# A change to a kernel

A Trainium2 kernel in raw Bass. Each change is traced through the code before it is run; then its result is given, and at the end why.

## The inputs

From the reference program:

~~~python
D_MODEL = 1024
BATCH = 1
SEQ = 512
DEPTH = 1
CTX_LEN = 256
GRID_W = 64
D_SSD = 1024
SSD_HEAD_DIM = 64
SSD_HEADS = D_SSD // SSD_HEAD_DIM
SSD_GROUPS = 4
SSD_HPG = SSD_HEADS // SSD_GROUPS
SSD_STATE = 128
SSD_CONV = 5
SSD_CHUNK = 128
D_CONV = 1024
SC_WIDTH = 3
D_MIX = D_SSD + D_CONV
XBC_DIM = D_SSD + 2 * SSD_GROUPS * SSD_STATE
IN_COLS = D_SSD + XBC_DIM + 2 * SSD_HEADS + 3 * D_CONV
PEER_HEADS = 8
PEER_N_KEYS = 128
PEER_N_EXPERTS = PEER_N_KEYS * PEER_N_KEYS
PEER_TOPK = 16
PEER_QUERY_DIM = 256
PEER_HALF = PEER_QUERY_DIM // 2
PEER_BLOCK = 128
N_MOD = 6
EPS = 1e-6
kernel_name = "hymba_ssd_shortconv_peer_prefix_block"
_drawn_inputs = setup_inputs
def setup_inputs(seed: int = 0) -> dict:
    key = jax.random.key(seed)
    ks = jax.random.split(key, 24)
    nrm = lambda k, shape, s: jax.random.normal(k, shape, jnp.float32) * s
    gain = lambda k, n: 1.0 + nrm(k, (DEPTH, n), 0.05)
    u = jax.random.uniform(ks[10], (DEPTH, 2, SSD_HEADS), jnp.float32)
    dt0 = jnp.exp(u * (np.log(0.1) - np.log(0.001)) + np.log(0.001)).astype(jnp.float32)
    dt_bias = dt0 + jnp.log(-jnp.expm1(-dt0))
    a_log = jnp.log(jax.random.uniform(ks[11], (DEPTH, 2, SSD_HEADS), jnp.float32, 1.0, 16.0))
    return {
        'x': nrm(ks[0], (BATCH, SEQ, D_MODEL), 1.0),
        'c': nrm(ks[1], (BATCH, D_MODEL), 1.0),
        'ctx': nrm(ks[2], (BATCH, CTX_LEN, D_MODEL), 1.0),
        'c_ctx': nrm(ks[3], (D_MODEL,), 1.0),
        'w_ada': nrm(ks[4], (DEPTH, D_MODEL, N_MOD * D_MODEL), 0.5 * D_MODEL ** -0.5),
        'b_ada': nrm(ks[5], (DEPTH, N_MOD * D_MODEL), 0.02),
        'g_pre_mix': gain(ks[6], D_MODEL),
        'g_post_mix': gain(ks[7], D_MODEL),
        'g_pre_ffn': gain(ks[8], D_MODEL),
        'g_post_ffn': gain(ks[9], D_MODEL),
        'w_in': nrm(ks[12], (DEPTH, D_MODEL, IN_COLS), D_MODEL ** -0.5),
        'ssd_conv_w': nrm(ks[13], (DEPTH, SSD_CONV, XBC_DIM), SSD_CONV ** -0.5),
        'ssd_conv_b': nrm(ks[14], (DEPTH, XBC_DIM), 0.02),
        'ssd_dt_bias': dt_bias,
        'ssd_a_log': a_log,
        'ssd_d': 1.0 + nrm(ks[15], (DEPTH, SSD_HEADS), 0.1),
        'ssd_norm_g': gain(ks[16], D_SSD),
        'sc_conv_w': nrm(ks[17], (DEPTH, SC_WIDTH, D_CONV), SC_WIDTH ** -0.5),
        'sc_norm_g': gain(ks[18], D_CONV),
        'w_out': nrm(ks[19], (DEPTH, D_MIX, D_MODEL), D_MIX ** -0.5),
        'peer_w_q': nrm(ks[20], (DEPTH, D_MODEL, PEER_HEADS * PEER_QUERY_DIM), D_MODEL ** -0.5),
        'peer_keys': nrm(ks[21], (DEPTH, PEER_HEADS, 2, PEER_N_KEYS, PEER_HALF), PEER_HALF ** -0.5),
        'peer_u': nrm(ks[22], (DEPTH, PEER_N_EXPERTS, D_MODEL), D_MODEL ** -0.5),
        'peer_v': nrm(ks[23], (DEPTH, PEER_N_EXPERTS, D_MODEL), D_MODEL ** -0.5),
    }
def setup_inputs(seed=0):
    import zlib
    import numpy as np
    out = dict(_drawn_inputs(seed))
    spreads = {}
    factors = {'g_post_ffn': 3.797}
    for name, (base, spread) in spreads.items():
        noise = np.random.default_rng([zlib.crc32(name.encode()), seed]).standard_normal(out[name].shape)
        drawn = base * np.exp(spread * noise) if base else spread * noise
        out[name] = __import__('jax').numpy.asarray(drawn.astype(out[name].dtype))
    for name, factor in factors.items():
        out[name] = (out[name] * factor).astype(out[name].dtype)
    return out
~~~

## The kernel

This version passes the check below. Parts that the changes do not touch are left out, as marked.

~~~python
from contextlib import ExitStack
import concourse.bass as bass
from concourse import mybir
F32 = mybir.dt.float32
U32 = mybir.dt.uint32
ALU = mybir.AluOpType
ACT = mybir.ActivationFunctionType
AX = mybir.AxisListType.X
P = 128
EPS = 1e-6
KB = 256
CONV_K, SC_K = 5, 3
# ... lines 13 to 16 left out
def build(nc, x, c, ctx_in, c_ctx, w_ada, b_ada, g_pre_mix, g_post_mix, g_pre_ffn, g_post_ffn, w_in,
          conv_w, conv_b, dt_bias, a_log, d_skip, ssd_norm_g, sc_conv_w, sc_norm_g, w_out, w_q, keys,
          u_tab, v_tab, out):
    SEQ, D = x.shape[1], x.shape[2]
    CTX = ctx_in.shape[1]
    KD = D // P
    LT, CT = SEQ // P, CTX // P
    NT = LT + CT
    HEADS = dt_bias.shape[2]
    XBC = conv_w.shape[2]
    NXB = XBC // P
    NX = D // P
    NG = (NXB - NX) // 2
    HPG = HEADS // NG
    HD = D // HEADS
# ... lines 32 to 39 left out
    WCOL = 256
    WRING = 4
    plan = ["rowsA", "rowsB"] + [("ada1", g) for g in range(4)] + ["ada1T"]
    plan += [("hT", m, h) for m in range(NT) for h in range(2)]
    for ct in range(NXB):
# ... lines 45 to 50 stand in the diff
    plan.append("acs")
    fwd = [("f", m) for m in range(LT, NT)] + [("f", m) for m in range(LT - 1)]
# ... lines 53 to 68 stand in the diff
        SCHED.append(("step", k))
        if k + 2 < len(steps):
            SCHED.append(("x", k + 2))
    for m in range(LT):
        SCHED += [("cb", m), ("r", (m, 0))]
        if m:
            SCHED.append(("out", (m - 1, 1)))
        for g in range(NG):
# ... lines 77 to 82 left out
            SCHED.append(("y", (m, g)))
        SCHED += [("off", m), ("diag", (m, 1))]
        add_proj()
        SCHED.append(("out", (m, 0)))
# ... lines 87 to 104 stand in the diff
            plan += [(nm, n, h) for nm in ("of", "ob") for h in range(2)]
    plan.append("scsum")
    plan += [("row", r, h) for r in range(4) for h in range(2)]
    plan += [("yT", m, h) for m in range(LT) for h in range(2)]
# ... lines 109 to 121 left out
    with ExitStack() as stack:
        def sb(name, shape, dt=F32):
            return stack.enter_context(nc.sbuf_tensor(name, shape, dt))
        def sem(name):
            return stack.enter_context(nc.semaphore(name))
        arena = sb("arena", [P, 196 * KB])
        def at(kib, *dims):
            n = 1
            for d in dims:
                n *= d
            lo = int(kib * KB)
            v = arena[:, lo:lo + n]
            if len(dims) == 1:
                return v
            names = "abcd"[:len(dims)]
            return v.rearrange(f"p ({' '.join(names)}) -> p {' '.join(names)}", **dict(zip(names, dims)))
        wring = at(0, WRING, KD, WCOL)
        hTl, hTc = at(32, KD, SEQ), at(48, KD, CTX)
        xbl = at(56, NXB, SEQ)
        xbc_c = at(88, NCTX, CTX)
        zs = at(100, LT, D)
        scT = at(116, NX, SEQ)
        xin = at(164, NT, D)
        junk = at(100, NT, D)
        Bt = at(152, NT, NG * P)
        xs = at(164, NT, D)
        hf = at(56, LT, D)
        hb = at(132, LT, D)
        gcs, gcv, cv = at(88, 2, SEQ), at(92, 2, SEQ), at(96, 2, SEQ)
# ... lines 151 to 159 stand in the diff
        mix = [mixes[:, (m + 2) % LT] for m in range(LT)]
        sBt = at(152, 2, 512)
        ROW_GT1, ROW_GT2, ROW_SC2, ROW_SH2 = range(4)
# ... lines 163 to 178 left out
        NDG = 4
        diag = at(146, NDG, P)
        ident, upper, lower, ones = (sb(n, [P, P]) for n in ("ident", "upper", "lower", "ones"))
        colA, colB = sb("colA", [P, P]), sb("colB", [P, P])
        rowA, rowB = at(132, P), at(133, P)
        A_CW, A_CB, A_NG, A_SG, A_C = 0, 80, 96, 104, 112
        B_SW, B_GPM, B_GQM, B_GPF, B_GQF, B_BA = 0, 24, 32, 40, 48, 56
        nB = 104
# ... lines 187 to 193 stand in the diff
        SM = [P, 2, NT, HEADS]
        adec, acs = sb("adec", SM), sb("acs", SM)
        dts, eacs, edec, wst = sb("dts", SM), sb("eacs", SM), sb("edec", SM), sb("wst", SM)
# ... lines 197 to 200 left out
        epsc, modr = sb("epsc", [P, 1]), sb("modr", [P, 4 * KD])
        yacc, yoff = at(152, D), at(156, D)
        cbm = at(160, 2, NG, P)
# ... lines 204 to 218 left out
        full = [sem(f"bank{i}_full") for i in range(NBANK)]
        free = [sem(f"bank{i}_free") for i in range(NBANK)]
        s_rows, s_vec, s_x = sem("vector_rows_loaded"), sem("row_vectors_loaded"), sem("tokens_loaded")
        s_w = [sem(f"weights{i}_loaded") for i in range(WRING)]
        s_wused = sem("ada_weights_used")
        s_wq = [sem(f"query_weights{i}_loaded") for i in range(4)]
# ... lines 225 to 238 stand in the diff
        s_xss, s_xr, s_h2 = sem("x1_squares"), sem("x1_root"), sem("h2_ready")
        s_scur, s_cv, s_ge = sem("scores_staged"), sem("candidates_ranked"), sem("gate_exp")
        s_pick, s_eid = sem("experts_picked"), sem("expert_ids_ready")
        s_gsl = [sem(f"row{i}_landed") for i in range(NGS)]
        s_used, s_gelu = sem("row_used"), sem("gelu_ready")
        s_wexp, s_diag, s_peused = sem("weights_ready"), sem("diagonal_ready"), sem("row_multiplied")
        s_fss, s_froot, s_fin, s_out = sem("out_squares"), sem("out_root"), sem("out_ready"), sem("out_stored")
        s_dve, s_gate, s_pgate = sem("dve_step"), sem("dve_wait_passed"), sem("pool_wait_passed")
# ... lines 247 to 251 left out
        def claim(name):
            u = unit[name]
            if u >= NBANK:
                nc.tensor.wait_ge(free[u % NBANK], u // NBANK)
            return bank[u % NBANK]
        def filled(ins, name):
            ins.then_inc(full[unit[name] % NBANK], 1)
        def release(ins, name):
            ins.then_inc(free[unit[name] % NBANK], 1)
        def await_read(eng, name):
            u = unit[name]
            eng.wait_ge(free[u % NBANK], u // NBANK + 1)
        def await_filled(eng, name):
            u = unit[name]
            eng.wait_ge(full[u % NBANK], u // NBANK + 1)
        def await_bank(eng, name):
            await_filled(eng, name)
            return bank_of(name)
        loads, users = [], []
        def add_load(w, off, j, user):
            loads.append((w, off, j))
            users.append(user)
        N_ADA1, N_ADA2 = 2 * D // WCOL, 4 * D // WCOL
# ... lines 275 to 277 left out
        for n in range(XBC // WCOL):
            ct = 2 * n + 1
            add_load(w_in[0], O_XBC, n, ("xc" if ct < NCTX else "xl", ct))
        z_0 = len(loads)
        for n in range(D // WCOL):
# ... lines 283 to 293 stand in the diff
        for tp in range(2):
            for n in range(D // WCOL):
                for part in range(2):
# ... lines 297 to 302 left out
        def _(sp):
# ... lines 304 to 309 left out
            rB = [(B_SW, sc_conv_w[0].rearrange("k (c p) -> (k c) p", p=P)),
# ... lines 311 to 313 left out
                  (B_GQF, g_post_ffn.rearrange("a (c p) -> (a c) p", p=P)),
                  (B_BA, b_ada.rearrange("a (c p) -> (a c) p", p=P))]
            for dst, srcs in ((rowA, rA), (rowB, rB)):
# ... lines 317 to 325 stand in the diff
                        sp.wait_ge(s_wused, user)
                    else:
                        await_filled(sp, user)
                src = w[:, off + j * WCOL:off + (j + 1) * WCOL].rearrange("(k p) n -> p k n", p=P)
                sp.dma_start(wring[:, n % WRING], src).then_inc(s_w[n % WRING], 16)
            await_filled(sp, ("wo", 3, 1, 1))
            for n in range(WRING, 2 * WRING):
                src = w_q[0][:, n * WCOL:(n + 1) * WCOL].rearrange("(k p) n -> p k n", p=P)
                sp.dma_start(wqs[n], src).then_inc(s_wq[n - WRING], 16)
        @block.gpsimd
        def _(pool):
            nc.gpsimd.memset(ident[:], 0.0).then_inc(s_cst2, 1)
            nc.gpsimd.memset(upper[:], 1.0).then_inc(s_cst2, 1)
            nc.gpsimd.memset(lower[:], 1.0).then_inc(s_cst2, 1)
            nc.gpsimd.memset(ones[:], 1.0).then_inc(s_cst2, 1)
            nc.gpsimd.iota(iota_i[:], pattern=[[1, TOP]], base=0, channel_multiplier=0).then_inc(s_cst2, 1)
            pool.wait_ge(s_cst2, 5)
            nc.gpsimd.affine_select(out=ident[:], in_=ident[:], compare_op=ALU.not_equal, fill=1.0, base=0,
                                    pattern=[[-1, P]], channel_multiplier=1).then_inc(s_const, 1)
            nc.gpsimd.affine_select(out=upper[:], in_=upper[:], compare_op=ALU.is_ge, fill=0.0, base=0,
                                    pattern=[[1, P]], channel_multiplier=-1).then_inc(s_const, 1)
# ... lines 347 to 352 stand in the diff
                    nc.gpsimd.tensor_tensor(sqacc, scT[:, 0], scT[:, 0], ALU.mult).then_inc(s_sqa, 1)
                else:
                    if ct >= 2:
                        pool.wait_ge(s_sqa, ct)
                    nc.gpsimd.tensor_tensor(sq, scT[:, ct], scT[:, ct], ALU.mult).then_inc(s_sq, 1)
# ... lines 358 to 384 stand in the diff
                            adec[:, d, m, g * HPG:(g + 1) * HPG].unsqueeze(2).to_broadcast([P, HPG, P]),
                            ALU.mult).then_inc(s_atri, 1)
                    if waiting is not None:
                        squares(waiting)
                        waiting = None
                elif kind == "proj" and projs[n][0] == "gb":
# ... lines 391 to 397 stand in the diff
            pool.dma_start(kraw, keys[0].rearrange("h q n d -> n (h q) d")).then_inc(s_keys, 16)
            await_filled(pool, ("wo", 3, 1, 1))
            await_filled(pool, ("kT", NQ // 4 - 1))
            def tile(t, first):
                if not first:
                    pool.wait_ge(s_eid, t + PH)
                    nc.gpsimd.sem_inc(s_pgate, 1)
                for half, tab in enumerate((u_tab[0], v_tab[0])):
                    for k in range(NE):
                        n = half * NE + k
                        if first and n < NE and n % TOP == 0:
                            pool.wait_ge(s_eid, n // TOP + 1)
                            nc.gpsimd.sem_inc(s_pgate, 1)
                        if not (first and n < NGS):
# ... lines 412 to 422 left out
                            nc.gpsimd.sem_inc(s_pgate, 1)
# ... lines 424 to 430 left out
        def _(pe):
            mm, tr = nc.tensor.matmul, nc.tensor.transpose
            def weights(n):
                pe.wait_ge(s_w[n % WRING], 16 * (n // WRING + 1))
                return wring[:, n % WRING]
# ... lines 436 to 439 left out
            def ada(name, first, lhs, rows_):
                ps = claim(name)
                for i in range(2):
                    w = weights(first + i)
                    for k in range(KD):
                        last = mm(ps[0:rows_, i * WCOL:(i + 1) * WCOL], lhs(k), w[:, k, :],
                                  start=(k == 0), stop=(k == KD - 1))
                    if i == 0:
                        last.then_inc(s_wused, 1)
                filled(last, name)
            pe.wait_ge(s_cs, 1)
# ... lines 451 to 453 left out
            await_read(pe, ("ada1", 3))
# ... lines 455 to 464 left out
            await_read(pe, ("hT", NT - 1, 0))
            await_read(pe, ("hT", NT - 1, 1))
            def project_T(name, w, j, hT, n):
                ps = claim(name)
                for k in range(KD):
                    last = mm(ps[:, 0:n], w[:, k, j * P:(j + 1) * P], hT[:, k, :],
                              start=(k == 0), stop=(k == KD - 1))
                filled(last, name)
                return last
            for n in range(XBC // WCOL):
                w = weights(xbc_0 + n)
                for j in range(2):
                    ct = 2 * n + j
# ... lines 478 to 483 stand in the diff
                for k in range(KD):
                    last = mm(ps[:, m * 2 * HEADS:(m + 1) * 2 * HEADS], hT_tile(m, k), wdt[:, k, :],
                              start=(k == 0), stop=(k == KD - 1))
            filled(last, "dt")
            for hq in range(4):
                w = weights(z_0 + hq)
                for m in range(LT):
                    ps = claim(("z", hq, m))
                    for k in range(KD):
                        last = mm(ps[:, 0:WCOL], hT_tile(m, k), w[:, k, :],
                                  start=(k == 0), stop=(k == KD - 1))
                    filled(last, ("z", hq, m))
            pe.wait_ge(s_xb, NXB + NCTX)
            for m in range(NT):
                src, lo = (xbl, m * P) if m < LT else (xbc_c, (m - LT) * P)
# ... lines 499 to 503 left out
            for m in range(NT):
                src, lo = (xbl, m * P) if m < LT else (xbc_c, (m - LT) * P)
# ... lines 506 to 514 left out
            mm(ps[:, 0:NA], upper[:], ad[:, 0:NA], start=True, stop=True)
            mm(ps[:, NA:2 * NA], lower[:], ad[:, NA:2 * NA], start=True, stop=True)
            filled(mm(ps[:, 2 * NA:4 * NA], ones[:], ad, start=True, stop=True), "acs")
# ... lines 518 to 527 stand in the diff
                for h in range(2):
                    ps = claim(("st", k, h))
                    for g in range(2):
# ... lines 531 to 534 left out
            def c_times_b(m):
                ps = claim(("cb", m))
                for g in range(NG):
                    last = mm(ps[:, g * P:(g + 1) * P], xbl[:, NX + g, m * P:(m + 1) * P],
                              xbl[:, NX + NG + g, m * P:(m + 1) * P], start=True, stop=True)
# ... lines 540 to 563 stand in the diff
                    last.then_inc(s_mu, 1)
            def entering(m):
                await_read(pe, ("st", len(steps) - 1, 1))
                for nm, hs in (("of", hf), ("ob", hb)):
                    for h in range(2):
                        ps = claim((nm, m, h))
                        for g in range(2):
                            gg = 2 * h + g
# ... lines 572 to 584 stand in the diff
            ps = claim("scsum")
            pe.wait_ge(s_sqa, NX)
            for m in range(LT):
# ... lines 588 to 606 left out
            for tp in range(2):
                for h in range(2):
                    await_read(pe, ("yT", 2 * tp + 1, h))
# ... lines 610 to 625 left out
            def add_rows(m):
                acc = [claim(("vs", m, h)) for h in range(2)]
# ... lines 628 to 642 left out
            for m in range(LT):
# ... lines 644 to 649 left out
                await_read(pe, ("h2T", m, 1))
# ... lines 651 to 664 left out
                for q4 in range(NQ // 4):
                    ps = claim(("qT", m, q4))
                    await_read(pe, ("q", m, q4))
# ... lines 668 to 671 left out
                    await_read(pe, ("qT", m, q4))
# ... lines 673 to 680 left out
        def _(act):
            A = nc.scalar.activation
            act.dma_start(wdt[:], w_in[0][:, O_DT:O_GB].rearrange("(k p) n -> p k n", p=P)).then_inc(s_wdt, 16)
            act.dma_start(dtb[:], dt_bias.rearrange("a d h -> a (d h)").partition_broadcast(P)[:, 0]).then_inc(s_vec, 16)
            act.dma_start(alog[:], a_log.rearrange("a d h -> a (d h)").partition_broadcast(P)[:, 0]).then_inc(s_vec, 16)
# ... lines 686 to 692 stand in the diff
            act.wait_ge(s_dti, 1)
            A(rstd[:], ssum[:], ACT.Sqrt, bias=epsc[:, 0:1], scale=1.0 / D).then_inc(s_sqrt, 1)
            for g in range(4):
                ps = await_bank(act, ("ada1", g))
                release(A(mrow1[0:2, g * 512:(g + 1) * 512], ps[0:2, :], ACT.Copy), ("ada1", g))
            act.wait_ge(s_mod1, 1)
            for m in range(NT):
                v = 0 if m < LT else 1
                ps = await_bank(act, ("hT", m, 0))
# ... lines 702 to 705 left out
            for ct in range(NXB):
                await_read(act, ("xl", ct))
                A(xbl[:, ct], xbl[:, ct], ACT.Silu).then_inc(s_xb, 1)
# ... lines 709 to 724 stand in the diff
            for m in range(NT):
                ps = await_bank(act, ("bT", m))
                release(A(Bt[:, m, :], ps[:, :], ACT.Copy), ("bT", m))
            act.wait_ge(s_acs, 1)
            A(eacs[:], acs[:], ACT.Exp).then_inc(s_edec, 1)
            A(edec[:], tot, ACT.Exp).then_inc(s_edec, 1)
            A(wst[:], wst[:], ACT.Exp).then_inc(s_edec, 1)
            def group_squares(m):
                act.wait_ge(s_y, m + 1)
# ... lines 734 to 737 left out
            for kind, n in SCHED:
                if kind == "proj" and projs[n][0] == "gc":
                    ct = projs[n][1]
                    ps = await_bank(act, ("gc", ct))
# ... lines 742 to 759 stand in the diff
            act.wait_ge(s_gss, LT * NG)
            A(grs[:], gss[:], ACT.Sqrt, bias=epsc[:, 0:1], scale=1.0 / GW).then_inc(s_groot, 1)
            await_read(act, "scsum")
            A(scss[:], scss[:], ACT.Sqrt, bias=epsc[:, 0:1], scale=1.0 / D).then_inc(s_scr, 1)
            for r in range(4):
                for h in range(2):
                    ps = await_bank(act, ("row", r, h))
                    release(A(rows[r][:, h * 512:(h + 1) * 512], ps[:, :], ACT.Copy), ("row", r, h))
            for m in range(LT):
                ps = await_bank(act, ("yT", m, 0))
# ... lines 770 to 774 left out
            def sc_part(tp):
                for nq in range(4):
                    n = 4 * tp + nq
                    ps = await_bank(act, ("wo", nq, 1, tp))
                    if n >= 2:
                        await_read(act, ("wo", (n - 2) % 4, 0, (n - 2) // 4))
# ... lines 781 to 785 left out
                await_read(act, ("wo", 3, 0, tp))
            def norms(tp):
                a, b = 2 * tp, 2 * tp + 2
                for m in range(a, b):
                    A(h2[:, m], mix[m], ACT.Square, accum_out=mss[:, m:m + 1]).then_inc(s_mss, 1)
                act.wait_ge(s_mss, b)
                A(mrs[:, a:b], mss[:, a:b], ACT.Sqrt, bias=epsc[:, 0:1], scale=1.0 / D).then_inc(s_mr, 1)
# ... lines 793 to 864 left out
        def _(dve):
            V = nc.vector
            count, base = [0], [0]
            def post(ins):
                count[0] += 1
                ins.then_inc(s_dve, 1)
            def settle(back=0):
                dve.wait_ge(s_dve, base[0] + count[0] - back)
# ... lines 873 to 875 left out
            def read_link(ins, name):
                release(ins, name)
                await_read(dve, name)
            V.memset(epsc[:], EPS).then_inc(s_dti, 1)
            ps = await_bank(dve, "rowsA")
            release(V.tensor_copy(colA[:], ps[:, 0:P]), "rowsA")
            ps = await_bank(dve, "rowsB")
# ... lines 883 to 885 left out
            for m in range(NT):
                V.tensor_scalar(xin[:, m], xin[:, m], rstd[:, m:m + 1], None, ALU.mult).then_inc(s_xn, 1)
            ps = await_bank(dve, "ada1T")
# ... lines 889 to 896 left out
            for m in range(NT):
                v = 0 if m < LT else 1
                ps = await_bank(dve, ("hT", m, 1))
# ... lines 900 to 905 left out
            def tap(dst, src, k, taps, w):
                o = k - taps // 2
                n = dst.shape[-1]
                d = dst[:, :, max(0, -o):n - max(0, o)]
                s = src[:, :, max(0, o):n + min(0, o)]
                return V.scalar_tensor_tensor(out=d, in0=s, scalar=w, in1=d, op0=ALU.mult, op1=ALU.add)
            for ct in range(NXB):
                sides = [(("xl", ct), xbl[:, ct], SEQ, GRID)]
                if ct < NCTX:
                    sides.append((("xc", ct), xbc_c[:, ct], CTX, CTX))
                views = []
                for name, dst, n, wd in sides:
                    ps = await_bank(dve, name)
# ... lines 919 to 922 left out
                for k in (0, 1, 3, 4):
                    for i, (name, d, s) in enumerate(views):
                        settle(len(views) - 1 - (i if k == 4 else 0))
                        w = colA[:, A_CW + k * NXB + ct:A_CW + k * NXB + ct + 1]
                        if k == 4:
# ... lines 928 to 933 stand in the diff
                                 dtb[:].rearrange("p (d h) -> p d h", d=2).unsqueeze(2).to_broadcast(SM), ALU.add),
                      "dt")
            link(V.tensor_scalar(dta, dtx, -1.0, None, ALU.mult))
            link(V.tensor_tensor(dta, dta, dtx, ALU.min))
            V.sem_inc(s_dtx, 1)
            dve.wait_ge(s_dte, 1)
            link(V.tensor_scalar(dtu, dte, 1.0, None, ALU.add))
            V.sem_inc(s_dtx, 1)
# ... lines 942 to 953 left out
            V.sem_inc(s_a, 1)
            for m in range(NT):
                ps = await_bank(dve, ("xsT", m, 0))
                release(V.tensor_copy(xs[:, m, 0:512], ps[:, :]), ("xsT", m, 0))
            ps = await_bank(dve, "acs")
# ... lines 959 to 961 left out
            read_link(V.tensor_copy(tot.rearrange(flat), ps[:, 2 * NA:4 * NA]), "acs")
            link(V.tensor_tensor(wst[:], tot, acs[:], ALU.subtract))
            V.sem_inc(s_acs, 1)
            dve.wait_ge(s_edec, 3)
            link(V.tensor_tensor(wst[:], wst[:], dts[:], ALU.mult))
            await_read(dve, ("xsT", NT - 1, 1))
            await_read(dve, ("xsT", NT - 1, 0))
# ... lines 969 to 972 left out
            def scaled_x(k):
                d, m = steps[k]
                if k >= 2:
                    await_filled(dve, ("st", k - 2, 1))
                V.tensor_tensor(heads(xst[:, k % 2]), heads(xs[:, m]), per_head(wst[:, int(d == "b"), m, :]),
                                ALU.mult).then_inc(s_xst, 1)
            def step(k):
# ... lines 980 to 986 left out
                for h in range(2):
                    ps = await_bank(dve, ("st", k, h))
# ... lines 989 to 991 left out
                    else:
                        src = slots[i - 1]
# ... lines 994 to 998 left out
            def proj(n):
                kind, ct = projs[n]
                b = ct % 2
                d, s = rows_of(cv[:, b], GRID), rows_of(gcv[:, b], GRID)
                if kind == "v":
                    await_read(dve, ("gc", ct))
                    ps = await_bank(dve, ("v", ct))
                    read_link(V.tensor_tensor(gcv[:, b], gcs[:, b], ps[:, :], ALU.mult), ("v", ct))
                    link(V.tensor_scalar(d, s, wcol(ct, 1), None, ALU.mult))
                    link(tap(d, s, 0, SC_K, wcol(ct, 0)))
                    link(tap(d, s, 2, SC_K, wcol(ct, 2)))
# ... lines 1010 to 1026 stand in the diff
                    f = b - 2
                    if f % 2:
# ... lines 1029 to 1050 stand in the diff
                link(V.tensor_tensor(heads(yacc[:, cols]), heads(xs[:, m, cols]),
                                     per_head(drow[:, 8 * h:8 * h + 8], 8), ALU.mult))
                ps = await_bank(dve, ("y", m, h))
                read_link(V.tensor_tensor(yacc[:, cols], yacc[:, cols], ps[:, :], ALU.add), ("y", m, h))
            def output(md):
                m, di = md
                nm = ("of", "ob")[di]
                for h in range(2):
                    cols = slice(h * 512, (h + 1) * 512)
                    ps = await_bank(dve, (nm, m, h))
# ... lines 1061 to 1063 left out
                    link(V.tensor_tensor(yacc[:, cols], yacc[:, cols], yoff[:, cols], ALU.add))
                if di == 0:
                    return
# ... lines 1067 to 1077 stand in the diff
            post(V.tensor_tensor(mod2[:, 2 * KD:3 * KD], modr[:, 2 * KD:3 * KD], colB[:, B_GPF:B_GPF + KD], ALU.mult))
            V.tensor_copy(mod2[:, 3 * KD:4 * KD], modr[:, KD:2 * KD]).then_inc(s_mod2, 1)
            ps = await_bank(dve, "scsum")
# ... lines 1081 to 1093 left out
            V.sem_inc(s_scn, 1)
            for m in range(LT):
                ps = await_bank(dve, ("yT", m, 1))
# ... lines 1097 to 1101 left out
            for tp in range(2):
                for nq in range(4):
                    ps = await_bank(dve, ("wo", nq, 0, tp))
                    await_read(dve, ("wo", nq, 1, tp))
# ... lines 1106 to 1111 left out
                await_read(dve, ("wo", 3, 0, tp))
# ... lines 1113 to 1283 left out
def kernel(**inputs):
# ... lines 1285 to 1289 left out
    for name in _INS:
        a = np.ascontiguousarray(inputs[name])
        arrays[f"in_{name}"] = a
        args.append(nc.dram_tensor(f"in_{name}", a.shape, mybir.dt.from_np(a.dtype), kind="ExternalInput").ap())
# ... lines 1294 to 1297 left out
~~~

## The check

Each version is built for the chip and then run in the instruction-level simulator with its race detector on. The run must end, and the outputs must be finite and agree with the reference within bounds. A version can fail by a data race, a semaphore race, a deadlock, NaN or inf, wrong values, a read of memory that it has not written, or a refusal by the build. The simulator fills memory that was never written with NaN and refuses most reads of bytes that still belong to an earlier tile.

## Change 1, to the kernel above

~~~diff
--- before.py
+++ after.py
@@ -45,6 +45,8 @@
         plan.append(("xl", ct))
         if ct < NCTX:
             plan.append(("xc", ct))
+        if ct % 2:
+            plan.append(("ada2", ct // 2))
     plan.append("dt")
     plan += [("z", hq, m) for hq in range(4) for m in range(LT)]
     plan += [("xsT", m, h) for m in range(NT) for h in range(2)] + [("bT", m) for m in range(NT)]
@@ -53,16 +55,12 @@
     bwd = [("b", m) for m in reversed(range(LT, NT))] + [("b", m) for m in reversed(range(1, LT))]
     steps = [s for pair in zip(fwd, bwd) for s in pair]
     projs = [(kind, ct) for ct in range(NX) for kind in ("gc", "v", "gb")]
-    for g in range(8):
-        projs.insert(8 * (g // 2) + 6 + g % 2, ("ada2", g))
     SCHED = [("x", 0), ("x", 1)]
     n_proj = 0
     def add_proj():
         nonlocal n_proj
         if n_proj < len(projs):
             SCHED.append(("proj", n_proj))
-            if n_proj and projs[n_proj - 1][0] == "ada2":
-                SCHED.append(("adaT", projs[n_proj - 1][1]))
             n_proj += 1
     for k in range(len(steps)):
         add_proj()
@@ -87,18 +85,15 @@
     SCHED.append(("out", (LT - 1, 1)))
     while n_proj < len(projs):
         add_proj()
-    SCHED.append(("adaT", 7))
     for kind, n in SCHED:
         if kind == "proj":
             plan.append(projs[n])
-        elif kind == "adaT":
-            plan.append(("ada2T", n))
         elif kind == "step":
             plan += [("st", n, 0), ("st", n, 1)]
         elif kind == "cb":
             plan.append(("cb", n))
         elif kind == "r":
-            plan += [("rf", *n), ("rb", *n)]
+            plan.append(("r", *n))
         elif kind == "y" and n[1] % 2 == 0:
             plan.append(("y", n[0], n[1] // 2))
         elif kind == "off":
@@ -151,9 +146,12 @@
         sq, sqacc = at(148, SEQ), at(150, SEQ)
         atri = at(188, 4, HPG * P)
         mrow1 = at(140, 2 * D)
+        wada = at(116, 2, KD, WCOL)
+        asum = at(152, 2, 2 * WCOL)
         xst = at(188, 2, D)
-        xdt = at(180, 2, D)
-        mdec = at(48, 4, HPG * P)
+        after, before = at(184, P), at(184.5, P)
+        decay = at(48, 2, HPG * P)
+        mdec = at(52, 2, HPG * P)
         yT = at(56, NX, SEQ)
         x1 = at(32, LT, D)
         mixes = at(132, LT, D)
@@ -187,7 +185,6 @@
         cs = sb("cs", [P, 2, KD])
         mod1 = sb("mod1", [P, 2 * KD, 2])
         mod2 = sb("mod2", [P, 4 * KD])
-        mrow2 = sb("mrow2", [2, 512])
         ssum, rstd = sb("ssum", [P, NT]), sb("rstd", [P, NT])
         wdt = sb("wdt", [P, KD, 2 * HEADS])
         dtb, alog, drow = sb("dtb", [P, 2 * HEADS]), sb("alog", [P, 2 * HEADS]), sb("drow", [P, HEADS])
@@ -225,14 +222,15 @@
         s_atri = sem("log_decays_masked")
         s_wdt, s_x1, s_keys = sem("dt_weights_loaded"), sem("tokens_reloaded"), sem("keys_loaded")
         s_cst2, s_const, s_dti = sem("constants_filled"), sem("constants_built"), sem("eps_set")
+        s_wada, s_ak, s_asum = [sem(f"modulation_weights{i}_loaded") for i in range(2)], sem("product_added"), sem("products_summed")
         s_cs, s_mod1 = sem("silu_c_ready"), sem("mod1_ready")
         s_ss, s_sqrt, s_xn = sem("squares_summed"), sem("x_root_ready"), sem("x_normed")
         s_xb = sem("xbc_ready")
         s_dtx, s_dte, s_dtl = sem("dt_biased"), sem("dt_exp"), sem("dt_log")
         s_a, s_acs, s_edec = sem("decay_ready"), sem("acs_ready"), sem("decays_exp")
-        s_xst, s_xdt = sem("xst_ready"), sem("xdt_ready")
+        s_xst, s_tri = sem("xst_ready"), sem("strict_triangles")
         s_sq, s_sqa = sem("sc_squared"), sem("sc_squares_added")
-        s_dec, s_m, s_mu, s_y = sem("decay_exp"), sem("mdec_ready"), sem("mdec_used"), sem("y_ready")
+        s_m, s_mu, s_y = sem("mdec_ready"), sem("mdec_used"), sem("y_ready")
         s_gss, s_groot, s_yn = sem("group_squares"), sem("group_root"), sem("y_normed")
         s_scr, s_scn, s_mod2 = sem("sc_root"), sem("sc_normed"), sem("mod2_ready")
         s_mss, s_mr, s_x1n = sem("mix_squares"), sem("mix_root"), sem("x1_ready")
@@ -283,11 +281,7 @@
             add_load(w_in[0], 0, n, ("z", n, LT - 1))
         proj_load = {}
         for kind, n in projs:
-            if kind == "ada2":
-                proj_load[kind, n] = len(loads)
-                add_load(w_ada[0], 2 * D, 2 * n, N_ADA1 // 2 + n + 1)
-                add_load(w_ada[0], 2 * D, 2 * n + 1, (kind, n))
-            elif n % 2 == 0:
+            if n % 2 == 0:
                 proj_load[kind, n] = proj_load[kind, n + 1] = len(loads)
                 add_load(w_in[0], {"gc": O_GC, "v": O_V, "gb": O_GB}[kind], n // 2, (kind, n + 1))
         wo_0 = len(loads)
@@ -317,9 +311,10 @@
                 for r, src in srcs:
                     sp.dma_start(dst[r:r + src.shape[0], :], src).then_inc(s_rows, 16)
             for n, (w, off, j) in enumerate(loads):
-                if n == 3:
-                    sp.dma_start(xin[:, 0:LT], x[0].rearrange("(m p) d -> p m d", p=P)).then_inc(s_x, 16)
-                    sp.dma_start(xin[:, LT:NT], ctx_in[0].rearrange("(m p) d -> p m d", p=P)).then_inc(s_x, 16)
+                if 2 <= n < 2 + NT:
+                    m = n - 2
+                    src = x[0, m * P:(m + 1) * P] if m < LT else ctx_in[0, (m - LT) * P:(m - LT + 1) * P]
+                    sp.dma_start(xin[:, m], src).then_inc(s_x, 16)
                 if n >= WRING:
                     user = users[n - WRING]
                     if isinstance(user, int):
@@ -347,6 +342,36 @@
             nc.gpsimd.affine_select(out=lower[:], in_=lower[:], compare_op=ALU.is_ge, fill=0.0, base=0,
                                     pattern=[[-1, P]], channel_multiplier=1).then_inc(s_const, 1)
             nc.gpsimd.tensor_copy(iota_j[:], iota_i[:]).then_inc(s_const, 1)
+            ADA_STEPS = KD
+            def ada_step(n, k, acc, w, c_k):
+                if k == 0:
+                    nc.gpsimd.tensor_scalar(acc, w, c_k, None, ALU.mult).then_inc(s_ak, 1)
+                else:
+                    pool.wait_ge(s_ak, ADA_STEPS * n + k)
+                    nc.gpsimd.scalar_tensor_tensor(out=acc, in0=w, scalar=c_k, in1=acc,
+                                                   op0=ALU.mult, op1=ALU.add).then_inc(s_ak, 1)
+            def load_ada(n):
+                src = w_ada[0][:, 2 * D + n * WCOL:2 * D + (n + 1) * WCOL].rearrange("(k p) n -> p k n", p=P)
+                pool.dma_start(wada[:, n % 2], src).then_inc(s_wada[n % 2], 16)
+            await_filled(pool, ("ada1", 2))
+            load_ada(0)
+            load_ada(1)
+            pool.wait_ge(s_cs, 1)
+            for n in range(N_ADA2):
+                g, i = n // 2, n % 2
+                acc = asum[:, g % 2, i * WCOL:(i + 1) * WCOL]
+                if i == 0 and g >= 2:
+                    await_filled(pool, ("ada2", g - 2))
+                pool.wait_ge(s_wada[i], 16 * (g + 1))
+                for k in range(KD):
+                    w = wada[:, i, k, :]
+                    c_k = cs[:, 0, k:k + 1]
+                    ada_step(n, k, acc, w, c_k)
+                pool.wait_ge(s_ak, ADA_STEPS * (n + 1))
+                if i:
+                    nc.gpsimd.sem_inc(s_asum, 1)
+                if n + 2 < N_ADA2:
+                    load_ada(n + 2)
             def squares(ct):
                 await_read(pool, ("gb", ct))
                 if ct == 0:
@@ -358,27 +383,22 @@
                     pool.wait_ge(s_sq, ct)
                     pool.wait_ge(s_sqa, ct)
                     nc.gpsimd.tensor_tensor(sqacc, sqacc, sq, ALU.add).then_inc(s_sqa, 1)
-            def scaled_tokens(m):
-                if m == 0:
-                    pool.wait_ge(s_xst, 1)
-                else:
-                    await_filled(pool, ("y", m - 1, 1))
-                for d in range(2):
-                    nc.gpsimd.tensor_tensor(
-                        xdt[:, d].rearrange("p (h d) -> p h d", d=HD), xs[:, m].rearrange("p (h d) -> p h d", d=HD),
-                        dts[:, d, m, :].unsqueeze(2).to_broadcast([P, HEADS, HD]), ALU.mult).then_inc(s_xdt, 1)
             waiting = None
             for kind, n in SCHED:
-                if kind == "cb" :
-                    scaled_tokens(n)
-                elif kind == "r":
+                if kind == "r":
                     m, g = n
                     b = m * NG + g
                     if b == 0:
                         await_filled(pool, ("st", len(steps) - 1, 1))
+                        nc.gpsimd.tensor_copy(after, lower[:]).then_inc(s_tri, 1)
+                        nc.gpsimd.tensor_copy(before, upper[:]).then_inc(s_tri, 1)
+                        pool.wait_ge(s_tri, 2)
+                        for tri in (after, before):
+                            nc.gpsimd.affine_select(out=tri, in_=tri, compare_op=ALU.not_equal, fill=0.0, base=0,
+                                                    pattern=[[-1, P]], channel_multiplier=1).then_inc(s_tri, 1)
                     for d, tri in enumerate((upper, lower)):
                         if b >= 2:
-                            await_filled(pool, (("rf", "rb")[d], (b - 2) // NG, (b - 2) % NG))
+                            await_filled(pool, ("r", (b - 2) // NG, (b - 2) % NG))
                         nc.gpsimd.tensor_tensor(
                             atri[:, (2 * b + d) % 4].rearrange("p (r l) -> p r l", l=P),
                             tri[:].unsqueeze(1).to_broadcast([P, HPG, P]),
@@ -391,7 +411,8 @@
                     if waiting is not None:
                         squares(waiting)
                     waiting = projs[n][1]
-            squares(waiting)
+            if waiting is not None:
+                squares(waiting)
             await_filled(pool, ("gb", NX - 1))
             pool.dma_start(x1, x[0].rearrange("(m p) d -> p m d", p=P)).then_inc(s_x1, 16)
             pool.wait_ge(s_gss, LT * NG)
@@ -478,6 +499,12 @@
                     project_T(("xl", ct), w, j, hTl, SEQ)
                     if ct < NCTX:
                         project_T(("xc", ct), w, j, hTc, CTX)
+                ps = claim(("ada2", n))
+                pe.wait_ge(s_asum, n + 1)
+                for j in range(4):
+                    last = mm(ps[:, j:j + 1], asum[:, n % 2, j * P:(j + 1) * P], ones[:, 0:1],
+                              start=True, stop=True)
+                filled(last, ("ada2", n))
             ps = claim("dt")
             pe.wait_ge(s_wdt, 16)
             for m in range(NT):
@@ -518,10 +545,7 @@
             await_read(pe, ("bT", NT - 1))
             def proj(n):
                 kind, ct = projs[n]
-                if kind == "ada2":
-                    ada((kind, ct), proj_load[kind, ct], lambda k: cs[:, :, k], 2)
-                else:
-                    project_T((kind, ct), weights(proj_load[kind, ct]), ct % 2, hTl, SEQ)
+                project_T((kind, ct), weights(proj_load[kind, ct]), ct % 2, hTl, SEQ)
             def step(k):
                 d, m = steps[k]
                 pe.wait_ge(s_xst, k + 1)
@@ -540,24 +564,25 @@
                 filled(last, ("cb", m))
             def decay_sums(mg):
                 m, g = mg
-                for d, nm in enumerate(("rf", "rb")):
-                    ps = claim((nm, m, g))
-                    b = m * NG + g
+                b = m * NG + g
+                ps = claim(("r", m, g))
+                if b == 0:
+                    pe.wait_ge(s_tri, 4)
+                for d, tri in enumerate((after, before)):
                     pe.wait_ge(s_atri, 2 * b + d + 1)
-                    filled(mm(ps[:, :], ones[:], atri[:, (2 * b + d) % 4], start=True, stop=True), (nm, m, g))
+                    last = mm(ps[:, :], tri, atri[:, (2 * b + d) % 4], start=(d == 0), stop=(d == 1))
+                filled(last, ("r", m, g))
             def diagonal(mg):
                 m, g = mg
                 b = m * NG + g
                 name = ("y", m, g // 2)
                 yps = claim(name) if g % 2 == 0 else bank_of(name)
-                pe.wait_ge(s_m, 2 * (b + 1))
-                pe.wait_ge(s_xdt, 2 * (m + 1))
+                pe.wait_ge(s_m, b + 1)
                 for r in range(HPG):
                     h = g * HPG + r
                     col = (h % 8) * HD
-                    for d in range(2):
-                        last = mm(yps[:, col:col + HD], mdec[:, (2 * b + d) % 4, r * P:(r + 1) * P],
-                                  xdt[:, d, h * HD:(h + 1) * HD], start=(d == 0), stop=(d == 1))
+                    last = mm(yps[:, col:col + HD], mdec[:, b % 2, r * P:(r + 1) * P],
+                              xs[:, m, h * HD:(h + 1) * HD], start=True, stop=True)
                 if g % 2:
                     filled(last, name)
                 else:
@@ -572,13 +597,7 @@
                             last = mm(ps[:, g * GW:(g + 1) * GW], xbl[:, NX + NG + gg, m * P:(m + 1) * P],
                                       hs[:, m, gg * GW:(gg + 1) * GW], start=True, stop=True)
                         filled(last, (nm, m, h))
-            def ada_T(g):
-                ps = claim(("ada2T", g))
-                await_read(pe, ("ada2", g))
-                for j in range(4):
-                    last = tr(ps[:, 2 * j:2 * j + 2], mrow2[0:2, j * P:(j + 1) * P], ident[0:2, 0:2])
-                filled(last, ("ada2T", g))
-            parts = {"proj": proj, "adaT": ada_T, "step": step, "cb": c_times_b, "r": decay_sums, "y": diagonal, "off": entering}
+            parts = {"proj": proj, "step": step, "cb": c_times_b, "r": decay_sums, "y": diagonal, "off": entering}
             for kind, n in SCHED:
                 if kind in parts:
                     parts[kind](n)
@@ -686,7 +705,7 @@
             act.dma_start(drow[:], d_skip.partition_broadcast(P)[:, 0]).then_inc(s_vec, 16)
             await_read(act, "rowsA")
             A(cs[:].rearrange("p v k -> p (v k)"), colA[:, A_C:A_C + 2 * KD], ACT.Silu).then_inc(s_cs, 1)
-            act.wait_ge(s_x, 32)
+            act.wait_ge(s_x, NT * 16)
             for m in range(NT):
                 A(junk[:, m], xin[:, m], ACT.Square, accum_out=ssum[:, m:m + 1]).then_inc(s_ss, 1)
             act.wait_ge(s_ss, NT)
@@ -709,16 +728,16 @@
                 if ct < NCTX:
                     await_read(act, ("xc", ct))
                     A(xbc_c[:, ct], xbc_c[:, ct], ACT.Silu).then_inc(s_xb, 1)
-            for hq in range(4):
-                for m in range(LT):
-                    ps = await_bank(act, ("z", hq, m))
-                    release(A(zs[:, m, hq * WCOL:(hq + 1) * WCOL], ps[:, 0:WCOL], ACT.Silu), ("z", hq, m))
             act.wait_ge(s_dtx, 1)
             A(dte, dta, ACT.Exp).then_inc(s_dte, 1)
             act.wait_ge(s_dtx, 2)
             A(dtl, dtu, ACT.Ln).then_inc(s_dtl, 1)
             act.wait_ge(s_vec, 48)
             A(alog[:], alog[:], ACT.Exp).then_inc(s_dtl, 1)
+            for hq in range(4):
+                for m in range(LT):
+                    ps = await_bank(act, ("z", hq, m))
+                    release(A(zs[:, m, hq * WCOL:(hq + 1) * WCOL], ps[:, 0:WCOL], ACT.Silu), ("z", hq, m))
             for m in range(NT):
                 ps = await_bank(act, ("xsT", m, 1))
                 release(A(xs[:, m, 512:1024], ps[:, :], ACT.Copy), ("xsT", m, 1))
@@ -742,18 +761,13 @@
                     if ct >= 2:
                         await_read(act, ("v", ct - 2))
                     release(A(gcs[:, ct % 2], ps[:, :], ACT.Copy), ("gc", ct))
-                elif kind == "proj" and projs[n][0] == "ada2":
-                    g = projs[n][1]
-                    ps = await_bank(act, ("ada2", g))
-                    if g:
-                        await_filled(act, ("ada2T", g - 1))
-                    release(A(mrow2[0:2, :], ps[0:2, :], ACT.Copy), ("ada2", g))
                 elif kind == "r":
                     m, g = n
-                    for d, nm in enumerate(("rf", "rb")):
-                        await_read(act, (nm, m, g))
-                        buf = mdec[:, (2 * (m * NG + g) + d) % 4]
-                        A(buf, buf, ACT.Exp).then_inc(s_dec, 1)
+                    b = m * NG + g
+                    ps = await_bank(act, ("r", m, g))
+                    if b >= 2:
+                        act.wait_ge(s_m, b - 1)
+                    release(A(decay[:, b % 2], ps[:, :], ACT.Exp), ("r", m, g))
                     if g == 1 and m:
                         group_squares(m - 1)
             group_squares(LT - 1)
@@ -928,6 +942,12 @@
                             release(tap(d, s, k, CONV_K, w), name)
                         else:
                             post(tap(d, s, k, CONV_K, w))
+                if ct % 2:
+                    g = ct // 2
+                    ps = await_bank(dve, ("ada2", g))
+                    j = B_BA + 2 * KD + 4 * g
+                    release(V.tensor_tensor(modr[:, 4 * g:4 * g + 4], ps[:, 0:4], colB[:, j:j + 4], ALU.add),
+                            ("ada2", g))
             dve.wait_ge(s_vec, 48)
             ps = await_bank(dve, "dt")
             read_link(V.tensor_tensor(dtx, ps[:, 0:NT * 2 * HEADS].rearrange("p (m d h) -> p d m h", m=NT, d=2),
@@ -1010,17 +1030,12 @@
                 elif kind == "gb":
                     ps = await_bank(dve, ("gb", ct))
                     release(V.tensor_tensor(scT[:, ct], cv[:, b], ps[:, :], ALU.mult), ("gb", ct))
-            def ada_T(g):
-                ps = await_bank(dve, ("ada2T", g))
-                j = B_BA + 2 * KD + 4 * g
-                release(V.tensor_tensor(modr[:, 4 * g:4 * g + 4], ps[:, 0:8].rearrange("p (j v) -> p j v", v=2)[:, :, 0],
-                                        colB[:, j:j + 4], ALU.add), ("ada2T", g))
             def c_times_b(m):
                 cb = await_bank(dve, ("cb", m)).rearrange("p (g l) -> p g l", g=NG)
                 tri_g = lambda tri: tri[:].unsqueeze(1).to_broadcast([P, NG, P])
                 post(V.tensor_tensor(cbm[:, 0], cb, tri_g(upper), ALU.mult))
                 read_link(V.tensor_tensor(cbm[:, 1], cb, tri_g(lower), ALU.mult), ("cb", m))
-            def decay_sums(mg):
+            def dt_times_cb(mg):
                 m, g = mg
                 b = m * NG + g
                 if b >= 2:
@@ -1029,22 +1044,22 @@
                         await_filled(dve, ("y", f // NG, (f % NG) // 2))
                     else:
                         dve.wait_ge(s_mu, f // 2 + 1)
-                for d, nm in enumerate(("rf", "rb")):
-                    ps = await_bank(dve, (nm, m, g))
-                    buf = mdec[:, (2 * b + d) % 4]
-                    for r in range(HPG):
-                        h = g * HPG + r
-                        last = V.tensor_scalar(buf[:, r * P:(r + 1) * P], ps[:, r * P:(r + 1) * P],
-                                               acs[:, d, m, h:h + 1], 0.0, ALU.subtract, ALU.min)
-                    release(last, (nm, m, g))
+                for r in range(HPG):
+                    h = g * HPG + r
+                    post(V.tensor_scalar(mdec[:, b % 2, r * P:(r + 1) * P], cbm[:, 0, g],
+                                         dts[:, 0, m, h:h + 1], None, ALU.mult))
+                for r in range(HPG):
+                    h = g * HPG + r
+                    buf = mdec[:, b % 2, r * P:(r + 1) * P]
+                    settle(HPG - 1)
+                    post(V.scalar_tensor_tensor(out=buf, in0=cbm[:, 1, g], scalar=dts[:, 1, m, h:h + 1], in1=buf,
+                                                op0=ALU.mult, op1=ALU.add))
             def decay_matrix(mg):
                 m, g = mg
                 b = m * NG + g
-                for d in range(2):
-                    buf = mdec[:, (2 * b + d) % 4].rearrange("p (r l) -> p r l", l=P)
-                    dve.wait_ge(s_dec, 2 * b + d + 1)
-                    V.tensor_tensor(buf, buf, cbm[:, d, g].unsqueeze(1).to_broadcast([P, HPG, P]),
-                                    ALU.mult).then_inc(s_m, 1)
+                await_read(dve, ("r", m, g))
+                settle()
+                V.tensor_tensor(mdec[:, b % 2], mdec[:, b % 2], decay[:, b % 2], ALU.mult).then_inc(s_m, 1)
             def diagonal_part(mh):
                 m, h = mh
                 cols = slice(h * 512, (h + 1) * 512)
@@ -1067,11 +1082,12 @@
                 V.tensor_tensor(zs[:, m], zs[:, m], yacc, ALU.mult).then_inc(s_y, 1)
                 dve.wait_ge(s_y, m + 1)
             await_read(dve, ("z", 3, LT - 1))
-            parts = {"proj": proj, "adaT": ada_T, "x": scaled_x, "step": step, "cb": c_times_b,
-                     "r": decay_sums, "m": decay_matrix, "diag": diagonal_part, "out": output}
+            parts = {"proj": proj, "x": scaled_x, "step": step, "cb": c_times_b,
+                     "r": dt_times_cb, "m": decay_matrix, "diag": diagonal_part, "out": output}
             for kind, n in SCHED:
                 if kind in parts:
                     parts[kind](n)
+            await_read(dve, ("ada2", 7))
             link(V.tensor_scalar(modr[:, 2 * KD:3 * KD], modr[:, 2 * KD:3 * KD], 1.0, None, ALU.add))
             post(V.tensor_tensor(mod2[:, 0:KD], modr[:, 0:KD], colB[:, B_GQM:B_GQM + KD], ALU.mult))
             post(V.tensor_tensor(mod2[:, KD:2 * KD], modr[:, 3 * KD:4 * KD], colB[:, B_GQF:B_GQF + KD], ALU.mult))
~~~

### Trace

1. Hunks in order.
- Plan: `("ada2", ct // 2)` joins after each odd ct; `ada2T`, `rf` and `rb` go, and one `r` bank per (m, g) stays.
- Arena: `wada` at 116, `asum` at 152, `after`/`before` at 184, `decay` at 48, `mdec` at 52; `xdt` and `mrow2` go.
- Semaphores: `s_wada`, `s_ak`, `s_asum`, `s_tri` in; `s_xdt`, `s_dec` out.
- SP: six token DMAs, one per tile, at n = 2..7.
- Pool: the modulation product by `tensor_scalar` and `scalar_tensor_tensor`; the triangles; `scaled_tokens` gone.
- PE: column sums through `ones`; two matmuls into one `r` bank; one diagonal matmul per head.
- ACT: `s_x` wait of 96; the dt Exp and Ln moved ahead of z; Exp from PSUM into `decay`.
- DVE: `modr` from the `ada2` bank; dt folded into `mdec`; one multiply by `decay`.

2. Plan and PE order. D_SSD + 2·4·128 = 2048, so NXB = 16 and `range(XBC // WCOL)` is 8 trips. Trip n = 0 claims xl0, (xc0), xl1, (xc1), then `claim(("ada2", n))`. The plan puts `("ada2", 0)` after xl1/xc1, the same order. Trip 7 claims xl14, xl15, ada2 7, since xc is only for ct < NCTX. DVE takes xl, xc and then ada2 in the same order through `if ct % 2`, and releases the bank from its `tensor_tensor`. Units agree.

3. Addresses of `wada`. KB = 256 fp32, so one arena unit is 1 KiB per partition. `wada = at(116, 2, KD, WCOL)` has 2·8·256 = 4096 fp32 = 16 KiB: 116 to 132. Slot 0 is 116..124 and slot 1 is 124..132. Who else uses these bytes early? `scT` at 116..132 is first written by DVE in `proj` "gb", after the phase of steps begins. `zs` is 100..116, disjoint. `junk = at(100, NT, D)` has 6·1024 fp32 = 24 KiB: 100..124. Thus `junk[:, 4]` is 116..120 and `junk[:, 5]` is 120..124: exactly `wada[:, 0]`.

4. Is the `junk` write ordered with the load of `wada[:, 0]`? ACT writes `A(junk[:, m], xin[:, m], ACT.Square, ...)` for m = 0..5 after `act.wait_ge(s_x, NT * 16)`, that is 96. Pool issues `load_ada(0)` after `s_cst2` and `await_filled(pool, ("ada1", 2))`. The `pool.wait_ge(s_cs, 1)` stands after the load, and `s_cs` is raised by ACT before its Squares anyway.

What must happen before `("ada1", 2)` is filled? PE needs `s_cs`, weight loads 0..5, and bank claims. The plan gives rowsA 0, rowsB 1, ada1 2..5, so `("ada1", 2)` is unit 4; with eight banks of PSUM the claim has no wait. NBANK itself is left out. Loads 4 and 5 wait on the users of loads 0 and 1, both PE events of `("ada1", 0)`: `s_wused` and its fill. ACT reads ada1 banks only after the Sqrt, but no claim at units 4 or less depends on such a read. No Square of ACT is in that chain.

5. The converse: does ACT's Square wait for Pool's load, or for its readers? ACT waits on rowsA, `s_x`, `s_ss`. The s_x increments come from SP. SP's order is x0 L2, x1 L3, x2 (wait) L4, x3 (wait) L5, x4 (wait) L6, x5 (wait) L7. The last token DMA x5 is issued after the wait for load 2's user, which is the first half of `("ada1", 1)`, and has no link to `wada`. So neither order is imposed. The load may be issued as soon as load 5 lands and eight or sixteen matmuls finish; the Squares of tiles 4 and 5 come after x5 lands and four earlier Squares run. These fall close together in time, and either can be first. If the Square is later, `wada` holds squares of tokens; if the DMA is later, values are right by luck.

6. Could a left-out line close this? Pool's printed stretch from `iota_j` to `load_ada(0)` is contiguous, so no wait stands there. The left-out PE lines 436 to 439 and 451 to 453 would have to wait on `s_ss` or a token event; what is printed shows `s_ss` awaited by ACT, and tokens are consumed by DVE for `s_xn` and hT later, after `ada1`. The finding is an unordered write against write (and against the Pool read of `wada[:, 0]`).

7. `wada` slot reuse: `load_ada(n + 2)` follows `pool.wait_ge(s_ak, ADA_STEPS * (n + 1))`, 8 at n = 0, 128 at the last n, so all reads are complete. `s_wada[i]` has one DMA in flight per slot, 16·(g + 1) reaching 128. The DMA page of the Trainium skill asks for one semaphore per in-flight slot, which holds here.

8. `asum` at 152..156: `Bt` at 152..164 is written after bT, later than every ada2 matmul on PE's queue. Rewriting slot g % 2 waits for the fill of `("ada2", g - 2)`. The chained accumulate waits on `s_ak` before each step. The operands are in SBUF, which GpSimd needs; the `c_k` pointer scalar is written by ACT under `s_cs`, which is waited.

9. Triangles. `after` and `before` together are 184..185, in the tail of `xs` (164..188), tile 5. Its last reader is `scaled_x`, before the last `st`, and Pool awaits that fill at b = 0. `s_tri` reaches 2, then 4, and PE waits for 4. The result [s, l] is the sum over s < p <= l of forward decay, plus l <= p < s backward; one is empty off the diagonal and both on it. With masks in `cbm`, the values agree with the old difference form.

10. `mdec` and `decay`. `decay` 48..52 and `mdec` 52..56 replace hTc, whose PE readers end before dt. At b = 2 DVE waits on `s_mu` 1, the use of b = 0; at b = 3 on `("y", 0, 0)`; at b = 15 on y of f = 13, `("y", 3, 0)`. ACT at b waits for `s_m` b - 1, the multiply that read slot b % 2. `settle(HPG - 1)` lets the r-th accumulate see the r-th product. No cycle appears: the schedule issues r ahead of its y as before.

11. Weighing. Counts, banks and algebra hold. The failing spot is `junk[:, 4:6]` against `wada[:, 0]`, unordered on every schedule, since no wait joins ACT's Squares to Pool's load. Corrupted values would be a possible consequence, but the missing order itself is met first. Forecast: a data race between the ACT Square and the Pool-queue DMA.

Verdict before the run: it fails with a data race (chance of passing: 10 in 100).

### Result

The version was refused by the build.

~~~text
ValueError: I-196: Engine Pool is invalid for TensorScalarPtr instruction. Must be DVE. A scalar_tensor_tensor runs only on the Vector engine (DVE), and the compiler refuses the program. Use nc.vector.scalar_tensor_tensor
  line 1311, in kernel: build(nc, *args, out)
  line 330, in build: @block.gpsimd
  line 369, in _: ada_step(n, k, acc, w, c_k)
  line 351, in ada_step: nc.gpsimd.scalar_tensor_tensor(out=acc, in0=w, scalar=c_k, in1=acc,
~~~

## Trying a fix

The message says that Pool may not run `scalar_tensor_tensor`; that instruction belongs to DVE. Line 369 calls `ada_step`, whose line 351 builds it inside the block at line 330. Line 1311 is only the call of `build`. At k = 0 the helper builds `tensor_scalar`, which passed; the refusal comes at the `else` branch that the change added. Pool therefore needs a product and a separate add. Multiplying `w` in place needs no new bytes, because its slot is reloaded only after the final `s_ak` wait. Each later k then counts two, so `ADA_STEPS` becomes 1 + 2·7 = 15. No other printed Pool line uses the instruction. Steps 4 and 5 also leave `junk[:, 4:6]` and `wada[:, 0]` unordered; a wait for six `s_ss` supplies that order.

~~~diff
--- before.py
+++ after.py
@@ -343,16 +343,17 @@
                                     pattern=[[-1, P]], channel_multiplier=1).then_inc(s_const, 1)
             nc.gpsimd.tensor_copy(iota_j[:], iota_i[:]).then_inc(s_const, 1)
-            ADA_STEPS = KD
+            ADA_STEPS = 2 * KD - 1
             def ada_step(n, k, acc, w, c_k):
                 if k == 0:
                     nc.gpsimd.tensor_scalar(acc, w, c_k, None, ALU.mult).then_inc(s_ak, 1)
                 else:
-                    pool.wait_ge(s_ak, ADA_STEPS * n + k)
-                    nc.gpsimd.scalar_tensor_tensor(out=acc, in0=w, scalar=c_k, in1=acc,
-                                                   op0=ALU.mult, op1=ALU.add).then_inc(s_ak, 1)
+                    nc.gpsimd.tensor_scalar(w, w, c_k, None, ALU.mult).then_inc(s_ak, 1)
+                    pool.wait_ge(s_ak, ADA_STEPS * n + 2 * k)
+                    nc.gpsimd.tensor_tensor(acc, acc, w, ALU.add).then_inc(s_ak, 1)
             def load_ada(n):
                 src = w_ada[0][:, 2 * D + n * WCOL:2 * D + (n + 1) * WCOL].rearrange("(k p) n -> p k n", p=P)
                 pool.dma_start(wada[:, n % 2], src).then_inc(s_wada[n % 2], 16)
             await_filled(pool, ("ada1", 2))
+            pool.wait_ge(s_ss, NT)
             load_ada(0)
             load_ada(1)
~~~

Both replacement forms are used elsewhere on Pool. Before the add at k, the wait for 15n + 2k counts the product and the previous add; at k = 7 the add brings the total to 15(n + 1), matching the reload wait. The `s_ss` wait rests on token loads and ACT Squares, neither of which needs the Pool loads, so no cycle appears. The remaining risk is a second fault in the large change that the refusal hid, in a left-out line or an arena overlap. Chance of passing: 82 in 100.

The patched version passed the check.

The run confirms that the split multiply and add builds on Pool and gives right values in the simulator; it was not run on a chip. The patch cures the fault. No run tested the `s_ss` wait alone, and it orders more than the shared bytes need: `load_ada(1)` waits too, though `junk` covers only `wada[:, 0]`.

## Why change 1 failed

The deciding rule comes from the build's own refusal: `scalar_tensor_tensor` runs only on the Vector engine, whatever its operands, values or waits. Before the change these lines were protected because PE formed the modulation product by matmuls, and the printed fused calls were `V.scalar_tensor_tensor` in `tap`.

A second fault, which no run has shown, stands in the trace: two writers of the same bytes need an order between them.

On a chip. The build refuses this version, so no program exists and nothing reaches a chip.

The trace in hindsight. Step 8 went wrong. It closed with "The operands are in SBUF, which GpSimd needs; the `c_k` pointer scalar is written by ACT under `s_cs`". That checked memory and ordering, and assumed that Pool accepts `scalar_tensor_tensor` at all. The other printed calls of it, in `tap` and in this change's `dt_times_cb`, are on the Vector engine, and the printed Pool arithmetic of the passing kernel uses `tensor_tensor`. That made the engine the open question, though those signs alone do not prove the refusal.

The missing order of steps 3 to 6 follows from the printed lines, with `junk` over 100..124 and `wada[:, 0]` over 116..124, unless one of the left-out PE lines that step 6 names waits on the Squares. It was not simulated in the refused version, since the build comes first, so ranking it ahead of the build was wrong. The patched version closes it with `pool.wait_ge(s_ss, NT)`, so no run shows whether the race detector would have reported it.

Step 10 also has a slip, with no bearing on the result: it ends the PE readers of `hTc` before dt. The dt matmuls run over all `NT` tiles through `hT_tile(m, k)`, context tiles included, so those reads end with dt. `mdec` and `decay` are first written in the later `r` steps.

To carry over. When a change gives an engine an instruction that engine did not issue before, check that the instruction itself is allowed there before checking its operands and waits; here `scalar_tensor_tensor` was refused on Pool.
